# A change to a kernel

A Trainium2 kernel in raw Bass. Each change is traced through the code before it is run; then its result is given, and at the end why.

## The inputs

From the reference program:

~~~python
D_MODEL = 1024
BATCH = 1
SEQ = 128
DEPTH = 2
DEC_BATCH = 1
DEC_SEQ = 256
PAST_LEN = 128
GRID_W = 64
N_EVEN = (DEPTH + 1) // 2
N_ODD = DEPTH // 2
CONV_DIM = 512
CONV_K = 3
POOL_WINDOWS = (2, 4, 8, 16)
N_POOL = 4
POOL_DIM = 512
POOL_GROUP = POOL_DIM // N_POOL
EVEN_IN = 3 * CONV_DIM + POOL_DIM
EVEN_MIX = CONV_DIM + POOL_DIM
N_HEADS = 8
QK_NOPE = 128
QK_ROPE = 64
QK_HEAD = QK_NOPE + QK_ROPE
V_DIM = 128
Q_RANK = 384
KV_RANK = 256
ROPE_THETA = 10000.0
Q_BLOCK = 128
FNET_GROUPS = 4
FNET_GROUP_DIM = 64
FNET_DIM = FNET_GROUPS * FNET_GROUP_DIM
ODD_IN = Q_RANK + KV_RANK + QK_ROPE + FNET_DIM
ODD_MIX = N_HEADS * V_DIM + FNET_DIM
D_FF = 2816
N_EXPERTS = 8
TOP_K = 2
D_FF_EXPERT = 1792
ALPHA = (2 * DEPTH) ** 0.25
BETA = (8 * DEPTH) ** -0.25
LN_EPS = 1e-5
RMS_EPS = 1e-6
kernel_name = "hybrid_diffusion_prefix_trunk_step"
~~~

The reference program's inputs, by name, type and shape:

~~~text
x_prompt: float32 [1, 128, 1024]
x_sample: float32 [1, 256, 1024]
cache_ckv: float32 [1, 1, 128, 256]
cache_kpe: float32 [1, 1, 128, 64]
c: float32 [1, 1024]
c_ctx: float32 [1024]
ada_w: float32 [2, 1024, 6144]
ada_b: float32 [2, 6144]
ln_g: float32 [2, 2, 1024]
ln_b: float32 [2, 2, 1024]
ev_w_in: float32 [1, 1024, 2048]
ev_conv_w: float32 [1, 3, 512]
ev_pool_w: float32 [1, 4, 128, 128]
ev_pool_scale: float32 [1, 512]
ev_w_out: float32 [1, 1024, 1024]
ffn_w_gate: float32 [1, 1024, 2816]
ffn_w_up: float32 [1, 1024, 2816]
ffn_w_down: float32 [1, 2816, 1024]
od_w_in: float32 [1, 1024, 960]
od_q_norm: float32 [1, 384]
od_kv_norm: float32 [1, 256]
od_w_q_b: float32 [1, 384, 1536]
od_w_kv_b: float32 [1, 256, 2048]
od_fnet_w: float32 [1, 256, 256]
od_w_out: float32 [1, 1280, 1024]
moe_router: float32 [1, 1024, 8]
moe_w_gate: float32 [1, 8, 1024, 1792]
moe_w_up: float32 [1, 8, 1024, 1792]
moe_w_down: float32 [1, 8, 1792, 1024]
~~~

## The kernel

This version passes the check below. Parts that the changes do not touch are left out, as marked.

~~~python
from contextlib import ExitStack
import numpy as np
import concourse.bass as bass
from concourse import mybir
F32 = mybir.dt.float32
F32R = mybir.dt.float32r
I32 = mybir.dt.int32
ALU = mybir.AluOpType
ACT = mybir.ActivationFunctionType
AX = mybir.AxisListType
P = 128
D = 1024
KD = D // P
SEQ, DEC, PAST = 128, 256, 128
TOK = SEQ + DEC
NG = TOK // P
DEPTH = 2
CONV = 512
NPOOL = 4
WINDOWS = (2, 4, 8, 16)
FF = 2816
NF = FF // P
NH = 8
NOPE, ROPE, VD = 128, 64, 128
QR, KVR = 384, 256
FG, FGD = 4, 64
# ... lines 27 to 32 left out
LN_EPS, RMS_EPS = 1e-5, 1e-6
SCALE = float((NOPE + ROPE) ** -0.5)
SLOT = 6144
PANEL = SLOT // KD
# ... lines 37 to 44 left out
SCRATCH = 13504
TABLE = 16
def columns(parts):
    at, out = 0, {}
# ... lines 49 to 75 left out
    half = ROPE // 2
# ... lines 77 to 99 left out
        at = 0
# ... lines 101 to 111 left out
        n, at = self.n, self.n % RING
# ... lines 113 to 120 left out
        self.landed, self.used, self.units = [0] * 4, [0] * 4, {}
    def unit(self, name, slot, dmas):
        before = self.used[slot]
        self.landed[slot] += 16 * dmas
        self.used[slot] += 1
        self.units[name] = (slot, self.landed[slot], before)
# ... lines 127 to 133 left out
def plan():
# ... lines 135 to 137 left out
    for name, at in ((("evin", 0), 3), (("ada", 3), 0), (("evin", 1), 1), (("ada", 4), 2), (("evin", 2), 3),
                     (("ada", 5), 0), (("evin", 3), 1), (("ada", 6), 2), (("ada", 7), 3)):
# ... lines 140 to 154 stand in the diff
EV_ORDER = (3, 0, 1, 2)
# ... lines 156 to 158 left out
def build(nc, x_prompt, x_sample, cache_ckv, cache_kpe, c, c_ctx, ada_w, ada_b, ln_g, ln_b, ev_w_in, ev_conv_w,
# ... lines 160 to 163 left out
    with ctx:
# ... lines 165 to 171 left out
        WR = sb("ring", [P, 4, SLOT])
# ... lines 173 to 177 left out
        HT = sb("ht", [P, KD, TOK])
# ... lines 179 to 181 left out
        T = sb("temp", [P, D])
# ... lines 183 to 189 left out
        STG = sb("mod_stage", [P, 2, PANEL])
# ... lines 191 to 193 left out
        SM = sb("small", [P, 112])
        TAB = sb("item_table", [1, 1 + 3 * TABLE], I32)
        PICK = sb("picked_rows", [P, 2], I32)
        SCR = sb("scratch", [P, SCRATCH])
        scratch_at = nc.sbuf_base - 4 * SCRATCH
        PS = ctx.enter_context(nc.psum_tensor("ps", [P, 8, 512], F32))
# ... lines 200 to 202 left out
        ident = cst("ident")
# ... lines 204 to 210 left out
        ZW, UW = SEQ + DEC + 4, SEQ + DEC + 32
        UX, UB, Z, UP, ICNT, SA, SBB, CV, MIX, PW = carve(
            4 * TOK, 4 * TOK, 4 * ZW, 4 * UW, 4 * TOK, UW, UW, ZW, 8 * TOK, 4 * P)
        r4 = lambda a, n: a.rearrange("p (a n) -> p a n", a=n)
        UX, UB, Z, UP, ICNT, MIX, PW = (r4(a, n) for a, n in
# ... lines 216 to 218 left out
        SEGU = ((0, 8, SEQ), (SEQ, SEQ + 24, DEC))
# ... lines 220 to 225 stand in the diff
        KVN = AT[:, 3600:3600 + KVR]
        U, KDUP, QHT, CKT, FNW, GT = (r4(a, n) for a, n in ((U, NG), (KDUP, 4), (QHT, 3), (CKT, 2), (FNW, 2), (GT, 2)))
# ... lines 228 to 235 left out
        at = ring_at + 4 * ESLOTS * 2 * EW
# ... lines 237 to 249 left out
        TW = MS[:, 700:700 + 3 * NE * NG].rearrange("p (e g c) -> p e g c", e=NE, g=NG)
# ... lines 251 to 257 stand in the diff
            f3_ps gt pj_ps pj_a pj_d qrot_ps qp_ready s_ps nmax e_done p_ready pt_ps pt_ready o_ps o_ready
            lgt_ps lgt_sb lg_ps hkt_ps hk d_ready ex_ready m_ready pos_ps tab_ready pos_ready
            gu_ps esil eh t_ps yd ysb mp_ready disp_ps xe_done h_stored y_stored pick_ps pick_sb x_got rows_zero gate_passed y_full mean_ready sq_ready
# ... lines 261 to 267 stand in the diff
# ... lines 268 to 275 left out
        ring, ring_before_ff, pair_base = plan()
        FF_ITERS = (UNITS_FF - 1) // 2
        pieces = Pieces()
        FF_FIRST = [pieces.take(2) for _ in range(4)] + [pieces.take(1)]
# ... lines 280 to 282 left out
        FF_LAST = pieces.take(1)
# ... lines 284 to 311 left out
# ... lines 312 to 318 stand in the diff
        COMBOS = [(h, qt) for h in range(2) for qt in range(NG)]
        NC6 = len(COMBOS)
# ... lines 321 to 327 stand in the diff
# ... lines 328 to 333 left out
        def _(sp):
# ... lines 335 to 385 left out
            def ada(n):
                l, p = divmod(n, NPANEL)
                if n:
                    load(("ada", n), ada_w[l, :, p * PANEL:(p + 1) * PANEL])
                else:
                    dst = slot(("ada", 0)).rearrange("p (k n) -> p k n", k=KD)
                    src = ada_w[0].rearrange("(k p) n -> p k n", p=P)
                    half = PANEL // 2
                    sp.dma_start(dst[:, :, 0:half], src[:, :, 0:half]).then_inc(half_in, 16)
                    sp.dma_start(dst[:, :, half:PANEL], src[:, :, half:PANEL]).then_inc(landed[0], 16)
# ... lines 396 to 405 left out
            for t in range(2):
# ... lines 407 to 417 stand in the diff
                    for c in range(4):
                        ff_gate_up(ff_piece(i * 2 + b, c), i * 2 + (b + 1), c)
# ... lines 420 to 427 stand in the diff
            qb = od_w_q_b[0].rearrange("(k p) (h c) -> p k h c", p=P, h=NH)
            kvb = od_w_kv_b[0].rearrange("(k p) (h c) -> p k h c", p=P, h=NH)
            with sp.Fori(0, NH // 2) as i:
# ... lines 431 to 437 left out
                for k in range(2):
                    sp.dma_start(WR[:, 3, 1152 + 256 * k:1408 + 256 * k].rearrange("p (h c) -> p h c", h=2),
                                 kvb[:, k, two, 0:NOPE]).then_inc(landed[3], 16)
                    sp.dma_start(WR[:, 3, 1664 + 256 * k:1920 + 256 * k].rearrange("p (h c) -> p h c", h=2),
# ... lines 442 to 455 stand in the diff
# ... lines 456 to 484 left out
        def _(pool):
# ... lines 486 to 492 left out
            def ln_params(l, j):
                done = 2 * l + j
# ... lines 495 to 497 left out
                pool.wait_ge(stored, 16 * (done + 1))
                pool.dma_start(LG[:, :], ln_g[l, j].partition_broadcast(P)).then_inc(lnp_in, 16)
                pool.dma_start(LB[:, :], ln_b[l, j].partition_broadcast(P)).then_inc(lnp_in, 16)
# ... lines 501 to 509 stand in the diff
            pool.dma_start(ICNT, pool_inv.partition_broadcast(P)).then_inc(icnt_in, 16)
            pool.dma_start(ROUT[:, :, :], moe_router[0].rearrange("(k p) e -> p k e", p=P)).then_inc(rout_in, 16)
            pool.wait_ge(icnt_in, 16)
            pool.wait_ge(z_pad, 2)
            for g, win in enumerate(WINDOWS):
                pool.wait_ge(u_act, g + 1)
                src, width, step, bufs = UP[:, g, :], UW, 1, (SA, SBB)
# ... lines 517 to 529 left out
            pool.dma_start(token_rows[TOK:TOK + P, :], T[:, :]).then_inc(rows_zero, 16)
            for g in range(NG + 1):
                pool.dma_start(expert_sums[g * P:(g + 1) * P, :], T[:, :]).then_inc(rows_zero, 16)
# ... lines 533 to 541 stand in the diff
            pool.dma_start(FNW, od_fnet_w[0].rearrange("(k p) n -> p k n", p=P)).then_inc(fnw_in, 16)
# ... lines 543 to 555 stand in the diff
            pool.wait_ge(odn, 2)
            pool.dma_start(new_ckv[0, 0], U[:, 0, QR:QR + KVR]).then_inc(kv_out, 16)
            pool.dma_start(new_kpe[0, 0], U[:, 0, QR + KVR:QR + KVR + ROPE]).then_inc(kv_out, 16)
# ... lines 559 to 586 left out
        def _(act):
# ... lines 588 to 596 left out
            act.wait_ge(sc_pad, 1)
            nc.scalar.activation(SC[:, :, 0:2].rearrange("p k c -> p c k"),
                                 COLS[:, 19:35].rearrange("p (c k) -> p c k", c=2), ACT.Silu).then_inc(sc_ready, 1)
# ... lines 600 to 608 stand in the diff
                for q in (0, 1, 2, 3, 5):
                    g, half = divmod(q, 2)
# ... lines 611 to 627 left out
            for t in range(12):
# ... lines 629 to 632 left out
                else:
# ... lines 634 to 636 left out
                    last.then_inc(u_act, 1)
            for g in range(NPOOL):
# ... lines 639 to 652 stand in the diff
                act.wait_ge(ff_h, f + 1)
# ... lines 654 to 667 stand in the diff
                for b in range(2):
                    for c in range(RING):
                        high(ff_piece(i * 2 + b, c), ff_used(i * 2 + b, c))
# ... lines 671 to 693 stand in the diff
# ... lines 694 to 700 left out
            with act.Fori(0, NH // 2) as i:
# ... lines 702 to 704 left out
                for cc in range(NC6 + 2):
                    if cc < NC6:
# ... lines 707 to 710 left out
                        nc.scalar.activation(PB[:, cc % 2, 0:n], PS[:, cc % 2, 0:n], ACT.Exp, scale=SCALE,
                                             bias=SM[:, 104 + cc % 2:105 + cc % 2],
                                             accum_out=SM[:, 106 + cc % 2:107 + cc % 2]).then_inc(e_done, 1)
                    if cc >= 2:
                        b = cc - 2
# ... lines 716 to 722 stand in the diff
            act.wait_ge(kv_out, 32)
            for q in range(2 * NG):
                g, half = divmod(q, 2)
# ... lines 726 to 794 left out
        def _(dve):
# ... lines 796 to 810 left out
            def ada_cols(n):
                l, p = divmod(n, NPANEL)
                k = PANEL // P
                at = l * 6 * KD + p * k
                dve.wait_ge(cols_t, n + 1)
                V.tensor_tensor(MT[:, l, p * k:(p + 1) * k, :], PS[:, 7, 384:384 + 2 * k].rearrange("p (k c) -> p k c", c=2),
                                BCOLS[:, at:at + k].unsqueeze(2).broadcast_to([P, k, 2]), ALU.add).then_inc(cols_done, 1)
            def ada_stage(n):
                dve.wait_ge(mm_a, n + 1)
                if n >= 2:
                    dve.wait_ge(cols_t, n - 1)
                V.tensor_copy(STG[:, n % 2, 0:384], PS[:, 6, 0:384]).then_inc(st_a, 1)
                dve.wait_ge(mm_b, n + 1)
                V.tensor_copy(STG[:, n % 2, 384:768], PS[:, 7, 0:384]).then_inc(st_b, 1)
            def ada_gate(n, bank=6):
                a = slice(2 * (n % 2), 2 * (n % 2) + 2)
                dve.wait_ge(gates_t, n + 1)
                if n >= 2:
                    dve.wait_ge(stored, 16 * (n - 1))
                V.tensor_copy(GS[:, a, :], PS[0:KD, bank, 256 * (n % 2):256 * (n % 2) + 256].rearrange("k (a p) -> k a p", a=2))\
                    .then_inc(gates_out, 1)
            def ada_fold(st, panels):
                l, j = divmod(st, 2)
                dve.wait_ge(cols_done, panels)
                lg, lb = (COLS[:, at + (st - 1) * KD:at + st * KD].unsqueeze(2).broadcast_to([P, KD, 2]) for at in (35, 67))
                shift, scale = (MT[:, l, (3 * j + i) * KD:(3 * j + i + 1) * KD, :] for i in range(2))
                tmp = T[:, 0:2 * KD].rearrange("p (k c) -> p k c", c=2)
                if st == 1:
                    dve.wait_ge(rows_zero, 16 * (NG + 2))
                ch(V.tensor_tensor(tmp, scale, lb, ALU.mult))
                ch(V.tensor_tensor(shift, shift, tmp, ALU.add))
                V.tensor_tensor(scale, scale, lg, ALU.mult).then_inc(mt_ready, 1)
            def ada(group, between={}):
                for n in group:
                    if n > group[0]:
                        ada_cols(n - 1)
                    ada_stage(n)
                    if n in between:
                        between[n]()
                ada_cols(group[-1])
                for n in GATES_AT.get(group[-1], ()):
                    ada_gate(n)
                for st in FOLDS_AT.get(group[-1], ()):
                    ada_fold(st, group[-1] + 1)
            def rsqrt(n, at, count):
                v, r, w = SM[:, at:at + count], SM[:, at + count:at + 2 * count], SM[:, 46:46 + count]
                dve.wait_ge(sd_ready, n)
                ch(V.reciprocal(r, r))
                ch(V.tensor_tensor(w, v, r, ALU.mult))
# ... lines 860 to 866 stand in the diff
                    y = y_of(g)
                    if st:
                        dve.wait_ge(x_full, NG * (st - 1) + g + 1)
                    ch(V.tensor_tensor(T[:, :], y, GB[:, min(g, 1), :], ALU.mult))
                    ch(V.scalar_tensor_tensor(x, x, ALPHA, T[:, :], ALU.mult, ALU.add))
                    for b in range(2):
                        ch(V.bn_stats(SM[:, 16 + 6 * b:22 + 6 * b], X[:, g, b * 512:(b + 1) * 512]))
                    ch(V.bn_aggr(SM[:, 28 + 2 * g:30 + 2 * g], SM[:, 16:28]))
                    V.tensor_scalar(SM[:, 2 * g:2 * g + 1], SM[:, 29 + 2 * g:30 + 2 * g], LN_EPS, None, ALU.add).then_inc(var_ready, 1)
                def normalise(g):
                    x = X[:, g, :]
                    dve.wait_ge(var_ready, n_sd + g)
                    rsqrt(n_sd + g, 2 * g, 1)
                    V.tensor_scalar(x, x, SM[:, 28 + 2 * g:29 + 2 * g], SM[:, 2 * g + 1:2 * g + 2], ALU.subtract, ALU.mult)\
                        .then_inc(ln_x, 1)
                residual(0)
# ... lines 883 to 888 stand in the diff
                    dve.wait_ge(y_ps, NG * st + g + 1)
                    return PS[:, 2 * g:2 * g + 2, :].rearrange("p a n -> p (a n)")
                return y
            def modulate(st):
                l, j = divmod(st, 2)
                dve.wait_ge(mt_ready, st)
                dve.wait_ge(xt_t, 2 * NG * st + 5)
                for k in range(4):
                    last = V.tensor_scalar(HT[:, k, 2 * P:3 * P], PS[:, 4, k * P:(k + 1) * P],
                                           MT[:, l, (3 * j + 1) * KD + k, 1:2], MT[:, l, 3 * j * KD + k, 1:2],
                                           ALU.mult, ALU.add)
                last.then_inc(ht_d, 1)
# ... lines 901 to 925 left out
            for ct in range(4):
# ... lines 927 to 936 left out
                if ct < 2:
                    ada_cols(5 + ct)
                    ada_stage(6 + ct)
# ... lines 940 to 951 stand in the diff
                V.tensor_tensor(WS[:, at, 1, :], RAW[:, at, :], WS[:, at, 0, :].bitcast(F32), ALU.subtract)\
                    .then_inc(lo_done, 1)
            def ff_hidden(f, b):
# ... lines 955 to 958 left out
# ... lines 959 to 966 stand in the diff
                for b in range(2):
                    for c in range(RING):
                        low(ff_piece(i * 2 + b, c))
# ... lines 970 to 1007 stand in the diff
                V.tensor_tensor(x, T[:, 512:768], T[:, 768:1024], ALU.add).then_inc(signal, 1)
            dve.wait_ge(oddc_in, 32)
# ... lines 1010 to 1020 left out
# ... lines 1021 to 1026 stand in the diff
                ch.n = i * per + base
# ... lines 1028 to 1034 left out
                for cc in range(NC6 + 4):
# ... lines 1036 to 1049 left out
                    if cc >= 4:
                        b = cc - 4
                        h, qt = COMBOS[b]
                        dve.wait_ge(o_ps, i * NC6 + b + 1)
# ... lines 1054 to 1063 stand in the diff
            L, EQ, VI, K1, K2, L2, G, G2, M, PMX = (take() for _ in range(10))
# ... lines 1065 to 1078 left out
            best(L, m1, K1)
# ... lines 1080 to 1085 stand in the diff
            ch(V.scalar_tensor_tensor(PMX, PS[:, 0, 0:24].rearrange("p (g e) -> p g e", g=NG), 1.0, M, ALU.add, ALU.mult))
# ... lines 1087 to 1128 left out
            EX, PF, IX, CB, TF = row(320, 16), row(336, 16), row(352, 16), row(370, 256), row(640, 49)
# ... lines 1130 to 1213 left out
            def scaled(g):
                x = X[:, g, :]
                dve.wait_ge(sq_ready, g + 1)
# ... lines 1217 to 1223 stand in the diff
                summed(g)
# ... lines 1225 to 1227 left out
        def _(pe):
            mm, tr = nc.tensor.matmul, nc.tensor.transpose
# ... lines 1230 to 1234 left out
            def ada(group, after=None, between={}):
                for n in group:
                    ada_mm(n, after if n == group[0] else None, n - 1 if n > group[0] else None)
                    if n in between:
                        between[n]()
                ada_turn(group[-1], True)
                for n in GATES_AT.get(group[-1], ()):
                    pe.wait_ge(cols_done, group[-1] + 1)
                    ada_gate(n)
# ... lines 1244 to 1249 stand in the diff
                    if k == 0 and free:
                        release(last, ("ada", n))
# ... lines 1252 to 1265 stand in the diff
                        if (h, k) == (0, 4) and turn is not None:
# ... lines 1267 to 1273 left out
            def ada_gate(n, bank=6):
                l, j = divmod(n, 2)
                for cond in range(2):
                    at = (2 * j + cond) * P
                    last = tr(PS[0:KD, bank, at:at + P], MT[:, l, (3 * j + 2) * KD:(3 * j + 3) * KD, cond], ident)
# ... lines 1279 to 1286 stand in the diff
                    at = q if st else NG * half + g
# ... lines 1288 to 1295 stand in the diff
                pe.wait_ge(ht_d, st + 2)
# ... lines 1297 to 1372 left out
            def last_panel():
                ada_turn(7, True)
                pe.wait_ge(cols_done, 8)
# ... lines 1376 to 1382 stand in the diff
# ... lines 1383 to 1407 left out
            def ff_down(f, b, piece, start=False, stop=False, after=False):
                pe.wait_ge(fh_lo, f + 1)
                pe.wait_ge(lo_done, piece[0] + 1)
                for g in range(NG):
# ... lines 1412 to 1416 left out
                    if stop:
# ... lines 1418 to 1424 stand in the diff
            with pe.Fori(0, FF_ITERS) as i:
                for b in range(2):
# ... lines 1427 to 1429 left out
                    ff_down(f - 1, 1, unit[4])
# ... lines 1431 to 1472 stand in the diff
                cols = slice(f0 + j * P, f0 + (j + 1) * P)
                mm(PS[:, 2 * j, 0:256], U[:, 0, cols], dft("prompt"), start=True, stop=True).then_inc(f1_ps, 1)
# ... lines 1475 to 1477 left out
            for j in range(2):
                pe.wait_ge(fa, 2 * j + 2)
                for lo, n, a in ((0, SEQ, 0), (SEQ, DEC, 256)):
# ... lines 1481 to 1493 stand in the diff
            wv = WR[:, 3, 1664:2176].rearrange("p (k n) -> p k n", k=2)
# ... lines 1495 to 1548 left out
            def attn_ready(k):
                if k == 0:
# ... lines 1551 to 1566 stand in the diff
                        last = tr(PS[:, 0, TOK + g * NE:TOK + (g + 1) * NE], LT[:, g * P:(g + 1) * P], ident[0:NE, 0:NE])
                    last.then_inc(lg_ps, 1)
                g, half = divmod(q, 2)
# ... lines 1570 to 1575 stand in the diff
# ... lines 1576 to 1678 left out
~~~

## The check

Each version is built for the chip and then run in the instruction-level simulator with its race detector on. The run must end, and the outputs must be finite and agree with the reference within bounds. A version can fail by a data race, a semaphore race, a deadlock, NaN or inf, wrong values, a read of memory that it has not written, or a refusal by the build. The simulator fills memory that was never written with NaN and refuses most reads of bytes that still belong to an earlier tile.

## Change 1, to the kernel above

~~~diff
--- before.py
+++ after.py
@@ -140,15 +140,15 @@
         r.unit(name, at, 1)
     r.unit(("evout", 0), 0, 1)
     r.unit(("evout", 1), 1, 1)
-    for n, at in ((8, 2), (9, 3), (10, 1), (11, 2)):
+    for n, at in ((8, 3), (9, 2)):
         r.unit(("ada", n), at, 1)
     before_ff = list(r.used)
-    for name, at in ((("ada", 12), 1), (("odin", 0), 2), (("odin", 1), 3), (("ada", 13), 0)):
+    for name, at in ((("ada", 11), 3), (("ada", 12), 0), (("odin", 0), 1), (("odin", 1), 2), (("ada", 13), 0)):
         r.unit(name, at, 1)
     pair = (list(r.landed), list(r.used))
     for i in range(NH // 2):
         r.unit(("pair", i), 3, PAIR_DMAS)
-    for name, at in ((("odout", 0), 1), (("odout", 1), 2), (("ada", 14), 3), (("ada", 15), 2)):
+    for name, at in ((("odout", 0), 1), (("odout", 1), 2), (("ada", 14), 0), (("ada", 15), 3)):
         r.unit(name, at, 1)
     return r, before_ff, pair
 NROWS = 35 + 2 * 4 * KD
@@ -220,6 +220,7 @@
         SIL, HF = carve(TOK, TOK)
         HFS = nc.alloc_sbuf_tensor_at("sb_split_hidden", [P, 2, 2, TOK], F32R, offset=scratch_at + 4 * 1024)
         HX = AS[:, :].rearrange("p (s k n) -> p s k n", s=2, k=KD)
+        HOME = SCR[:, 2560:2560 + SLOT]
         (U, KDUP, CK, QHT, CKT, KPT, OC, FNW, GT, AT) = carve(
             NG * ODD_IN, 4 * P, KVR, 3 * TOK, 2 * 512, 512, ODD_ROWS.shape[1], 2 * FD, 2 * TOK, 4992)
         DC = AT[:, 2304:2304 + DFT_ROWS.shape[1]]
@@ -251,7 +252,7 @@
         ROWW = MS[:, 780:786].rearrange("p (a c) -> p a c", a=3)
         landed = [sem(f"landed{s}") for s in range(4)]
         used = [sem(f"used{s}") for s in range(4)]
-        names = """sc_pad cst_in rows_in x_in half_in stored lnp_in pw_in icnt_in oddc_in cache_in kvn_in
+        names = """sc_pad cst_in rows_in x_in half_in home_in stored lnp_in pw_in icnt_in oddc_in cache_in kvn_in
             fnw_in rout_in out_done kv_out rows_t cols_ready sc_ready mm_a mm_b st_a st_b cols_t cols_done mt_ready
             xt_t ht_a ht_d u_ps u_act u_dve z_pad mix_conv pp_ready pm_ps mix_pool y_ps var_ready sd_ready ln_x
             g_ps up_ps sil ff_h odi_ps odu ssq odn kd_ready odt_ps odt_a rot_ps kpt_ready f1_ps fa f2_ps ft
@@ -261,7 +262,7 @@
             gates_t gates_out x_full hi_done lo_done w_used hx_hi hx_lo fh_hi fh_lo xe_hi eht_hi eht_lo
             e_hi e_lo e_used dve_chain act_chain pool_chain""".split()
         s = {n: sem(n) for n in names}
-        (sc_pad, cst_in, rows_in, x_in, half_in, stored, lnp_in, pw_in, icnt_in, oddc_in, cache_in, kvn_in,
+        (sc_pad, cst_in, rows_in, x_in, half_in, home_in, stored, lnp_in, pw_in, icnt_in, oddc_in, cache_in, kvn_in,
          fnw_in, rout_in, out_done, kv_out, rows_t, cols_ready, sc_ready, mm_a, mm_b, st_a, st_b, cols_t, cols_done, mt_ready,
          xt_t, ht_a, ht_d, u_ps, u_act, u_dve, z_pad, mix_conv, pp_ready, pm_ps, mix_pool, y_ps, var_ready, sd_ready,
          ln_x, g_ps, up_ps, sil, ff_h, odi_ps, odu, ssq, odn, kd_ready, odt_ps, odt_a, rot_ps, kpt_ready,
@@ -312,7 +313,7 @@
         ff_used = lambda unit, c: unit * RING + (min(c, 3) + 1 if c < 5 else RING - 1)
         FF_LAST_USED = RING * (UNITS_FF - 1) + 1
         GATES_AT = {11: (2,), 15: (3,)}
-        FOLDS_AT = {11: (2,), 14: (3,)}
+        FOLDS_AT = {10: (2,), 14: (3,)}
         MIXER_PANELS = -(-2 * D // PANEL)
         HALF_PANELS = -(-3 * D // (2 * PANEL))
         EV_EARLY = 3
@@ -321,7 +322,7 @@
         def keys(qt):
             return (0, 1) if qt == 0 else (1, 4)
         def slot(name):
-            return WR[:, ring.units[name][0], :]
+            return HOME if name == ("ada", 10) else WR[:, ring.units[name][0], :]
         def wait_unit(eng, name):
             sl, land, _ = ring.units[name]
             eng.wait_ge(landed[sl], land)
@@ -407,11 +408,14 @@
                 load(("evout", t), ev_w_out[0, (1 - t) * 512:(2 - t) * 512, :])
             for n in (8, 9):
                 ada(n)
+            sp.wait_ge(mix_conv, 4)
+            sp.wait_ge(pp_ready, NPOOL)
+            sp.wait_ge(u_act, 12)
+            sp.dma_start(HOME.rearrange("p (k n) -> p k n", k=KD),
+                         ada_w[1, :, 2 * PANEL:3 * PANEL].rearrange("(k p) n -> p k n", p=P)).then_inc(home_in, 16)
             sp.wait_ge(used[0], ring_before_ff[0])
             for c in range(4):
                 ff_gate_up(FF_FIRST[c], 0, c)
-            for n in (10, 11):
-                ada(n)
             ff_down(FF_FIRST[4], 0, 0)
             with sp.Fori(0, FF_ITERS) as i:
                 for b in range(2):
@@ -420,8 +424,11 @@
                     ff_down(ff_piece(i * 2 + b, 4), i * 2 + b, 1)
                     ff_down(ff_piece(i * 2 + b, 5), i * 2 + (b + 1), 0)
             ff_down(FF_LAST, UNITS_FF - 1, 1)
+            sp.wait_ge(up_ps, NF)
+            ada(11)
+            sp.wait_ge(lo_done, FF_LAST[0] + 1)
+            ada(12)
             sp.wait_ge(y_ps, 2 * NG)
-            ada(12)
             for t in range(2):
                 load(("odin", t), od_w_in[0, :, t * 480:(t + 1) * 480])
             ada(13)
@@ -442,14 +449,14 @@
                                  kvb[:, k, two, NOPE:NOPE + VD]).then_inc(landed[3], 16)
             for t in range(2):
                 load(("odout", t), od_w_out[0, t * 640:(t + 1) * 640, :])
+            ada(14)
+            ada(15)
             sp.wait_ge(used[0], ring.used[0])
             for c in range(3):
                 expert_gate_up(e_piece(None, c), 0, 0, c)
-            ada(14)
             sp.wait_ge(used[1], ring.used[1])
             for c in range(3, ESLOTS):
                 expert_gate_up(e_piece(None, c), 0, 0, c)
-            ada(15)
             for g in range(NG):
                 sp.wait_ge(hk, 2 * (g + 1))
                 sp.dma_start(token_rows[g * P:(g + 1) * P, :], HK[:, g, :]).then_inc(h_stored, 16)
@@ -501,9 +508,9 @@
                 pool.dma_start(GB[:, :, :], gate_rows[l, 2 * j:2 * j + 2, :].partition_broadcast(P)).then_inc(lnp_in, 16)
             def gain_bias(done):
                 pool.wait_ge(lnp_in, 48 * (done + 1))
+                pool.wait_ge(ht_d, done + 3)
+                pool.wait_ge(xt_t, 2 * NG * (done + 2))
                 for g in range(NG):
-                    pool.wait_ge(ln_x, NG * done + g + 1)
-                    pool.wait_ge(xt_t, 2 * NG * (done + 1) + 2 * g + 2)
                     ch(pool.tensor_tensor(X[:, g, :], X[:, g, :], LG[:, :], ALU.mult))
                     pool.tensor_tensor(X[:, g, :], X[:, g, :], LB[:, :], ALU.add).then_inc(x_full, 1)
             pool.dma_start(PW, ev_pool_w[0].rearrange("g c d -> c g d")).then_inc(pw_in, 16)
@@ -533,9 +540,10 @@
             store_gate(0)
             ln_params(0, 0)
             store_gate(1)
+            pool.wait_ge(g_ps, 2)
             gain_bias(0)
             ln_params(0, 1)
-            pool.wait_ge(g_ps, 1)
+            pool.wait_ge(st_b, 11)
             pool.dma_start(OC, odd_rows).then_inc(oddc_in, 16)
             pool.dma_start(DC, dft_rows).then_inc(oddc_in, 16)
             pool.dma_start(KVN, od_kv_norm[0].partition_broadcast(P)).then_inc(kvn_in, 16)
@@ -543,13 +551,13 @@
             pool.dma_start(CK, cache_ckv[0, 0]).then_inc(cache_in, 16)
             for b in range(2):
                 pool.dma_start(KDUP[:, 1, b * ROPE:(b + 1) * ROPE], cache_kpe[0, 0]).then_inc(cache_in, 16)
+            gain_bias(1)
             store_gate(2)
-            gain_bias(1)
             ln_params(1, 0)
             for p in range(2 * NG):
                 g, b = divmod(p, 2)
-                if p == 0:
-                    pool.wait_ge(odu, 2 * NG)
+                if b == 0:
+                    pool.wait_ge(odu, 2 * g + 2)
                 last = pool.tensor_copy(KDUP[:, g if g == 0 else g + 1, b * ROPE:(b + 1) * ROPE],
                                         U[:, g, QR + KVR:QR + KVR + ROPE])
             last.then_inc(kd_ready, 1)
@@ -600,9 +608,17 @@
             def sqrt_of(n, at, count):
                 act.wait_ge(var_ready, n)
                 nc.scalar.activation(SM[:, at + count:at + 2 * count], SM[:, at:at + count], ACT.Sqrt).then_inc(sd_ready, 1)
-            def sqrt_ln(n):
+            def sqrt_ln(n, then={}):
                 for g in range(NG):
                     sqrt_of(n + g, 2 * g, 1)
+                    if g in then:
+                        then[g]()
+            def ada_stage(n):
+                act.wait_ge(mm_a, n + 1)
+                act.wait_ge(cols_t, n - 1)
+                nc.scalar.copy(STG[:, n % 2, 0:384], PS[:, 6, 0:384]).then_inc(st_a, 1)
+                act.wait_ge(mm_b, n + 1)
+                nc.scalar.copy(STG[:, n % 2, 384:768], PS[:, 7, 0:384]).then_inc(st_b, 1)
             def modulate(st):
                 l, j = divmod(st, 2)
                 act.wait_ge(mt_ready, st)
@@ -639,14 +655,18 @@
                 act.wait_ge(pm_ps, g + 1)
                 nc.scalar.activation(MIX[:, 4 + g, :], PS[:, 4 + g % 2, 0:TOK], ACT.Identity,
                                      scale=COLS[:, 12 + g:13 + g]).then_inc(mix_pool, 1)
-            sqrt_ln(1)
-            modulate(1)
             def high(piece, used_up):
                 n, at, land = piece
                 act.wait_ge(raw_in[at], land)
                 if used_up is not None:
                     act.wait_ge(w_used, used_up)
                 nc.scalar.copy(WS[:, at, 0, :], RAW[:, at, :]).then_inc(hi_done, 1)
+            def stage_and_first_piece():
+                ada_stage(8)
+                act.wait_ge(used[1], ring_before_ff[1])
+                high(FF_FIRST[0], None)
+            sqrt_ln(1, {1: stage_and_first_piece, 2: lambda: ada_stage(9)})
+            modulate(1)
             def ff_hidden(f, b):
                 act.wait_ge(g_ps, f + 1)
                 nc.scalar.activation(SIL, PS[:, 6, 0:TOK], ACT.Silu).then_inc(sil, 1)
@@ -654,14 +674,13 @@
                 nc.scalar.copy(HFS[:, b, 0, :], HF).then_inc(fh_hi, 1)
             act.wait_ge(ht_d, 3)
             act.wait_ge(ht_a, 7)
+            act.wait_ge(used[3], ring_before_ff[3])
             for k in range(KD):
-                if k == 0:
-                    act.wait_ge(used[3], ring_before_ff[3])
                 nc.scalar.copy(HX[:, 0, k, :], HT[:, k, :]).then_inc(hx_hi, 1)
-            for at in (1, 2):
-                act.wait_ge(used[at], ring_before_ff[at])
-            for c in range(5):
-                high(FF_FIRST[c], None)
+                if k == 5:
+                    act.wait_ge(used[2], ring_before_ff[2])
+                if k % 2:
+                    high(FF_FIRST[(k + 1) // 2], None)
             ff_hidden(0, 0)
             ff_hidden(1, 1)
             with act.Fori(0, FF_ITERS) as i:
@@ -671,23 +690,22 @@
                     ff_hidden(i * 4 + (2 + 2 * b), 0)
                     ff_hidden(i * 4 + (3 + 2 * b), 1)
             high(FF_LAST, FF_LAST_USED)
-            sqrt_ln(4)
+            sqrt_ln(4, {0: lambda: ada_stage(10), 1: lambda: ada_stage(11)})
             modulate(2)
-            for q in range(2 * NG):
-                h, g = divmod(q, NG)
-                act.wait_ge(odi_ps, q + 1)
-                nc.scalar.copy(U[:, g, h * 480:(h + 1) * 480], PS[:, q, 0:480]).then_inc(odu, 1)
-            act.wait_ge(odu, 2 * NG)
             for g in range(NG):
-                for b, (lo, n) in enumerate(((0, QR), (QR, KVR))):
-                    last = nc.scalar.activation(T[:, b * 512:b * 512 + n], U[:, g, lo:lo + n], ACT.Square,
-                                                accum_out=SM[:, 40 + 3 * b + g:41 + 3 * b + g])
-                    act_last = last
-                    if (g, b) != (NG - 1, 1):
-                        act_last.then_inc(act_chain, 1)
-                        act.wait_ge(act_chain, 2 * g + b + 1)
-            act_last.then_inc(ssq, 1)
-            sqrt_of(7, 64, 18)
+                for h in range(2):
+                    act.wait_ge(odi_ps, 2 * g + h + 1)
+                    nc.scalar.copy(U[:, g, h * 480:(h + 1) * 480], PS[:, 2 * g + h, 0:480]).then_inc(odu, 1)
+                act.wait_ge(odu, 2 * g + 2)
+                if g:
+                    act.wait_ge(act_chain, g)
+                nc.scalar.activation(T[:, 256:256 + QR], U[:, g, 0:QR], ACT.Square, accum_out=SM[:, 40 + g:41 + g])\
+                    .then_inc(act_chain, 1)
+                if g:
+                    act.wait_ge(ssq, g)
+                nc.scalar.activation(T[:, 640:640 + KVR], U[:, g, QR:QR + KVR], ACT.Square, accum_out=SM[:, 43 + g:44 + g])\
+                    .then_inc(ssq, 1)
+                sqrt_of(7 + g, 64 + 12 * g, 6)
             for q in range(6):
                 act.wait_ge(odt_ps, q + 1)
                 if q < 3:
@@ -716,7 +734,7 @@
                         n = P * (keys(COMBOS[b][1])[1] - keys(COMBOS[b][1])[0])
                         act.wait_ge(pt_ps, i * NC6 + b + 1)
                         nc.scalar.copy(PTB[:, b % 2, 0:n], PS[:, 2 + b % 2, 0:n]).then_inc(pt_ready, 1)
-            sqrt_ln(8)
+            sqrt_ln(10, {1: lambda: ada_stage(14), 2: lambda: ada_stage(15)})
             modulate(3)
             act.wait_ge(lgt_ps, 1)
             nc.scalar.copy(LT, PS[0:NE, 0, 0:TOK]).then_inc(lgt_sb, 1)
@@ -860,7 +878,7 @@
                 ch(V.tensor_tensor(w, w, r, ALU.mult))
                 ch(V.tensor_scalar(w, w, -0.5, 1.5, ALU.mult, ALU.add))
                 ch(V.tensor_tensor(r, r, w, ALU.mult))
-            def layer_norm(st, n_sd, y_of):
+            def layer_norm(st, n_sd, y_of, then={}):
                 dve.wait_ge(lnp_in, 48 * (st + 1))
                 def residual(g):
                     x = X[:, g, :]
@@ -883,6 +901,8 @@
                 for g in range(1, NG):
                     residual(g)
                     normalise(g - 1)
+                    if g - 1 in then:
+                        then[g - 1]()
                 normalise(NG - 1)
             def y_psum(st):
                 def y(g):
@@ -940,12 +960,12 @@
             ada_cols(7)
             ada_gate(1)
             ada_fold(1, 8)
-            layer_norm(0, 1, y_psum(0))
-            def split_h():
-                for k in range(KD):
-                    dve.wait_ge(hx_hi, k + 1)
-                    V.tensor_tensor(HX[:, 1, k, :], HT[:, k, :], HX[:, 0, k, :].bitcast(F32), ALU.subtract).then_inc(hx_lo, 1)
-            ada(range(8, 12), {8: lambda: modulate(1), 10: split_h})
+            def columns_and_fold(n):
+                ada_cols(n)
+                for st in FOLDS_AT.get(n, ()):
+                    ada_fold(st, n + 1)
+            layer_norm(0, 1, y_psum(0), {1: lambda: ada_cols(8)})
+            modulate(1)
             def low(piece):
                 n, at, _ = piece
                 dve.wait_ge(hi_done, n + 1)
@@ -959,8 +979,14 @@
                 V.tensor_tensor(HF, SIL, PS[:, 7, 0:TOK], ALU.mult).then_inc(ff_h, 1)
                 dve.wait_ge(fh_hi, f + 1)
                 V.tensor_tensor(HFS[:, b, 1, :], HF, HFS[:, b, 0, :].bitcast(F32), ALU.subtract).then_inc(fh_lo, 1)
-            for c in range(5):
-                low(FF_FIRST[c])
+            low(FF_FIRST[0])
+            for k in range(KD):
+                dve.wait_ge(hx_hi, k + 1)
+                V.tensor_tensor(HX[:, 1, k, :], HT[:, k, :], HX[:, 0, k, :].bitcast(F32), ALU.subtract).then_inc(hx_lo, 1)
+                if k == 1:
+                    ada_cols(9)
+                if k % 2:
+                    low(FF_FIRST[(k + 1) // 2])
             ff_hidden(0, 0)
             ff_hidden(1, 1)
             with dve.Fori(0, FF_ITERS) as i:
@@ -970,38 +996,39 @@
                     ff_hidden(i * 4 + (2 + 2 * b), 0)
                     ff_hidden(i * 4 + (3 + 2 * b), 1)
             low(FF_LAST)
-            layer_norm(1, 4, y_psum(1))
+            layer_norm(1, 4, y_psum(1), {0: lambda: columns_and_fold(10), 1: lambda: ada_cols(11)})
             modulate(2)
-            ada([12])
-            dve.wait_ge(odu, 2 * NG)
+            ada_gate(2)
             f0 = QR + KVR + ROPE
-            dve.wait_ge(ssq, 1)
             for g in range(NG):
+                at = 64 + 12 * g
+                dve.wait_ge(odu, 2 * g + 2)
                 for b in range(FG):
-                    at = 6 * (g * FG + b)
-                    ch(V.bn_stats(T[:, at:at + 6], U[:, g, f0 + b * FGD:f0 + (b + 1) * FGD]))
-                    ch(V.bn_aggr(T[:, 100 + at:102 + at], T[:, at:at + 6]))
-            ch(V.tensor_scalar(SM[:, 64:67], SM[:, 40:43], 1.0 / QR, RMS_EPS, ALU.mult, ALU.add))
-            ch(V.tensor_scalar(SM[:, 67:70], SM[:, 43:46], 1.0 / KVR, RMS_EPS, ALU.mult, ALU.add))
-            V.tensor_scalar(SM[:, 70:82], T[:, 101:101 + 72:6], LN_EPS, None, ALU.add).then_inc(var_ready, 1)
-            dve.wait_ge(var_ready, 7)
-            rsqrt(7, 64, 18)
-            for g in range(NG):
-                last = V.tensor_scalar(U[:, g, 0:QR], U[:, g, 0:QR], SM[:, 82 + g:83 + g], None, ALU.mult)
-            last.then_inc(odn, 1)
-            dve.wait_ge(kvn_in, 16)
-            for g in range(NG):
-                last = V.scalar_tensor_tensor(U[:, g, QR:QR + KVR], U[:, g, QR:QR + KVR], SM[:, 85 + g:86 + g], KVN,
-                                              ALU.mult, ALU.mult)
-            last.then_inc(odn, 1)
-            for g in range(NG):
+                    st = 6 * (g * FG + b)
+                    ch(V.bn_stats(T[:, st:st + 6], U[:, g, f0 + b * FGD:f0 + (b + 1) * FGD]))
+                    ch(V.bn_aggr(T[:, 100 + st:102 + st], T[:, st:st + 6]))
+                dve.wait_ge(act_chain, g + 1)
+                ch(V.tensor_scalar(SM[:, at:at + 1], SM[:, 40 + g:41 + g], 1.0 / QR, RMS_EPS, ALU.mult, ALU.add))
+                dve.wait_ge(ssq, g + 1)
+                ch(V.tensor_scalar(SM[:, at + 1:at + 2], SM[:, 43 + g:44 + g], 1.0 / KVR, RMS_EPS, ALU.mult, ALU.add))
+                st = 6 * g * FG
+                V.tensor_scalar(SM[:, at + 2:at + 6], T[:, 101 + st:101 + st + 6 * FG:6], LN_EPS, None, ALU.add)\
+                    .then_inc(var_ready, 1)
+                dve.wait_ge(var_ready, 7 + g)
+                rsqrt(7 + g, at, 6)
+                V.tensor_scalar(U[:, g, 0:QR], U[:, g, 0:QR], SM[:, at + 6:at + 7], None, ALU.mult).then_inc(odn, 1)
+                dve.wait_ge(kvn_in, 16)
+                V.scalar_tensor_tensor(U[:, g, QR:QR + KVR], U[:, g, QR:QR + KVR], SM[:, at + 7:at + 8], KVN,
+                                       ALU.mult, ALU.mult).then_inc(odn, 1)
                 for b in range(FG):
                     j = g * FG + b
                     part = U[:, g, f0 + b * FGD:f0 + (b + 1) * FGD]
-                    last = V.tensor_scalar(part, part, T[:, 100 + 6 * j:101 + 6 * j], SM[:, 88 + j:89 + j],
+                    last = V.tensor_scalar(part, part, T[:, 100 + 6 * j:101 + 6 * j], SM[:, at + 8 + b:at + 9 + b],
                                            ALU.subtract, ALU.mult)
+                if g < NG - 1:
+                    last.then_inc(odn, 1)
             last.then_inc(odn, 1)
-            ada([13])
+            ada([12])
             def rope(x, ps, signal):
                 ch(V.tensor_tensor(T[:, 512:768], x, odc("cos"), ALU.mult))
                 ch(V.tensor_tensor(T[:, 768:1024], ps, odc("sin"), ALU.mult))
@@ -1021,6 +1048,7 @@
             for j in range(2):
                 dve.wait_ge(f3_ps, j + 1)
                 V.tensor_copy(GT[:, j, :], PS[:, j, 0:TOK]).then_inc(gt if j == 0 else o_ready, 1)
+            ada([13])
             per = 2 + NC6 * 2
             base = ch.n
             with dve.Fori(0, NH // 2) as i:
@@ -1054,10 +1082,9 @@
                         V.tensor_copy(HT[:, bass.ds(i * 2 + h, 1), qt * P:(qt + 1) * P],
                                       PS[:, 4 + b % 2:5 + b % 2, 0:P]).then_inc(o_ready, 1)
             ch.n = base + per * (NH // 2)
-            layer_norm(2, 8, y_psum(2))
-            ada([14])
+            layer_norm(2, 10, y_psum(2), {1: lambda: columns_and_fold(14)})
             modulate(3)
-            ada([15])
+            ada_cols(15)
             b3 = lambda a: a.unsqueeze(2).broadcast_to([P, NG, NE])
             cut = iter(range(8, 900, 24))
             take = lambda: MS[:, next(cut) + 4:][:, 0:24].rearrange("p (g e) -> p g e", g=NG)
@@ -1080,6 +1107,7 @@
             ch(V.scalar_tensor_tensor(L2, K1, -1e30, L, ALU.mult, ALU.add))
             best(L2, m2, K2)
             V.tensor_tensor(M, K1, K2, ALU.add).then_inc(m_ready, 1)
+            ada_gate(3, 7)
             V.tensor_tensor(MS[:, 0:3], m2, m1, ALU.subtract).then_inc(d_ready, 1)
             dve.wait_ge(m_ready, 1)
             dve.wait_ge(pos_ps, 1)
@@ -1217,7 +1245,7 @@
                 dve.wait_ge(mean_ready, g + 1)
                 ch(V.tensor_scalar(SM[:, 2 * g:2 * g + 1], SM[:, 20 + g:21 + g], 1.0 / D, LN_EPS, ALU.mult, ALU.add))
                 ch(V.scalar_tensor_tensor(x, x, SM[:, 16 + g:17 + g], LG[:, :], ALU.add, ALU.mult))
-                rsqrt(11 + g, 2 * g, 1)
+                rsqrt(13 + g, 2 * g, 1)
                 V.scalar_tensor_tensor(x, x, SM[:, 2 * g + 1:2 * g + 2], LB[:, :], ALU.mult, ALU.add).then_inc(y_full, 1)
             summed(0)
             for g in range(1, NG):
@@ -1244,6 +1272,8 @@
             def ada_turn(n, free):
                 pe.wait_ge(st_a, n + 1)
                 pe.wait_ge(st_b, n + 1)
+                if n:
+                    pe.wait_ge(cols_done, n)
                 for k in range(PANEL // P):
                     last = mm(PS[:, 7, 384 + 2 * k:386 + 2 * k], STG[:, n % 2, k * P:(k + 1) * P], cst("quarters"),
                               start=True, stop=True)
@@ -1252,14 +1282,17 @@
                 last.then_inc(cols_t, 1)
             def ada_mm(n, after=None, turn=None):
                 w = slot(("ada", n)).rearrange("p (k n) -> p k n", k=KD)
+                if n == 10:
+                    pe.wait_ge(home_in, 16)
+                elif n:
+                    wait_unit(pe, ("ada", n))
                 if n:
-                    wait_unit(pe, ("ada", n))
                     pe.wait_ge(st_a, n)
                 else:
                     pe.wait_ge(half_in, 16)
                 for h in range(2):
                     if h and n:
-                        pe.wait_ge(cols_done, n)
+                        pe.wait_ge(st_b, n)
                     if h and n == 0:
                         wait_unit(pe, ("ada", 0))
                     for k in range(KD):
@@ -1279,8 +1312,8 @@
                 last.then_inc(gates_t, 1)
             def release(ins, name):
                 ins.then_inc(used[ring.units[name][0]], 1)
-            def x_turned(st, after=None):
-                for q in range(2 * NG):
+            def x_turned(st, groups=range(NG)):
+                for q in (2 * g + half for g in groups for half in range(2)):
                     g, half = divmod(q, 2)
                     if half == 0:
                         pe.wait_ge(ln_x, NG * (st - 1) + g + 1) if st else pe.wait_ge(x_in, 32)
@@ -1288,8 +1321,6 @@
                     for b in range(4):
                         k = half * 4 + b
                         last = tr(PS[:, at, b * P:(b + 1) * P], X[:, g, k * P:(k + 1) * P], ident)
-                        if (q, b) == (0, 0) and after:
-                            release(last, after)
                     last.then_inc(xt_t, 1)
             def h_ready(st):
                 pe.wait_ge(ht_a, 5 * st + 2)
@@ -1376,7 +1407,12 @@
                 ada_gate(1)
             project_out([("evout", 0), ("evout", 1)], 4, lambda k: MIX[:, (k + 4) % 8, :], mix_ready, None, {0: last_panel})
             pe.wait_ge(gates_out, 2)
-            ada(range(8, 12), ("evout", 1), {8: lambda: x_turned(1)})
+            ada_mm(8, ("evout", 1))
+            x_turned(1, (0,))
+            ada_turn(8, True)
+            ada_mm(9)
+            x_turned(1, (1, 2))
+            ada_turn(9, True)
             h_ready(1)
             def product(out, left, right, start, stop):
                 (lh, ll), (rh, rl) = left, right
@@ -1418,7 +1454,7 @@
                         last.then_inc(y_ps, 1)
                 if not stop:
                     last.then_inc(w_used, 1)
-            pe.wait_ge(gates_out, 3)
+            pe.wait_ge(cols_done, 10)
             ff_gate_up(0, 0, FF_FIRST[0:4])
             ff_gate_up(1, 1, FF_FIRST[0:4])
             ff_down(0, 0, FF_FIRST[4], start=True, after=True)
@@ -1431,42 +1467,53 @@
                     ff_gate_up(f + 1, 1, unit[0:4])
                     ff_down(f, 0, unit[5], after=True)
             ff_down(NF - 1, 1, FF_LAST, stop=True)
-            x_turned(2)
-            ada([12])
+            ada_mm(10)
+            x_turned(2, (0,))
+            ada_turn(10, False)
+            ada_mm(11)
+            x_turned(2, (1,))
+            ada_turn(11, True)
+            x_turned(2, (2,))
+            pe.wait_ge(cols_done, 12)
+            ada_gate(2)
             h_ready(2)
             for q in range(2 * NG):
-                h, g = divmod(q, NG)
+                g, h = divmod(q, 2)
                 w = slot(("odin", h))[:, 0:3840].rearrange("p (k n) -> p k n", k=KD)
                 if g == 0:
                     wait_unit(pe, ("odin", h))
                 for k in range(KD):
                     last = mm(PS[:, q, 0:480], HT[:, k, g * P:(g + 1) * P], w[:, k, :], start=(k == 0), stop=(k == KD - 1))
-                    if (q, k) == (NG, 0):
+                    if (q, k) == (2 * NG - 1, 0):
                         release(last, ("odin", 0))
                 last.then_inc(odi_ps, 1)
             def latents_turned():
                 pe.wait_ge(odu, 2 * NG)
-                pe.wait_ge(odn, 1)
-                for q in range(3):
-                    for g in range(NG):
+                pe.wait_ge(cache_in, 48)
+                for q in range(2):
+                    tr(PS[:, 3 + q, P:2 * P], CK[:, q * P:(q + 1) * P], ident)
+                for g in range(NG):
+                    pe.wait_ge(odn, 3 * g + 1)
+                    for q in range(3):
                         last = tr(PS[:, q, g * P:(g + 1) * P], U[:, g, q * P:(q + 1) * P], ident)
-                    last.then_inc(odt_ps, 1)
-                pe.wait_ge(cache_in, 48)
-                pe.wait_ge(odn, 2)
-                for q in range(2):
-                    for kg in range(4):
-                        src = CK[:, q * P:(q + 1) * P] if kg == 1 else U[:, max(kg - 1, 0), QR + q * P:QR + (q + 1) * P]
-                        last = tr(PS[:, 3 + q, kg * P:(kg + 1) * P], src, ident)
-                    last.then_inc(odt_ps, 1)
+                        if g == NG - 1:
+                            last.then_inc(odt_ps, 1)
+                    pe.wait_ge(odn, 3 * g + 2)
+                    kg = g + 1 if g else 0
+                    for q in range(2):
+                        last = tr(PS[:, 3 + q, kg * P:(kg + 1) * P], U[:, g, QR + q * P:QR + (q + 1) * P], ident)
+                        if g == NG - 1:
+                            last.then_inc(odt_ps, 1)
                 pe.wait_ge(kd_ready, 1)
                 for kg in range(4):
                     last = tr(PS[:, 5, kg * P:(kg + 1) * P], KDUP[:, kg, :], ident)
                 last.then_inc(odt_ps, 1)
-            ada([13], ("odin", 1), {13: latents_turned})
+            pe.wait_ge(gates_out, 3)
+            ada([12], ("odin", 1), {12: latents_turned})
             pe.wait_ge(oddc_in, 32)
             pe.wait_ge(odt_a, 6)
             mm(PS[:, 6, 0:DEC], odc("rot"), KPT[:, 2 * P:4 * P], start=True, stop=True).then_inc(rot_ps, 1)
-            pe.wait_ge(odn, 3)
+            pe.wait_ge(odn, 3 * NG)
             dl = dft("latent").rearrange("p (k n) -> p k n", k=2)
             f0 = QR + KVR + ROPE
             for j in range(2):
@@ -1481,13 +1528,16 @@
                     mm(PS[:, 4 + j, lo:lo + n], odc("chan_cos"), FA[:, j, a:a + n], start=True, stop=False)
                     last = mm(PS[:, 4 + j, lo:lo + n], odc("chan_nsin"), FA[:, j, a + n:a + 2 * n], start=False, stop=True)
                 last.then_inc(f2_ps, 1)
+            pe.wait_ge(kpt_ready, 1)
+            ada_mm(13)
             pe.wait_ge(fnw_in, 16)
             pe.wait_ge(ft, 2)
             for j in range(2):
                 for k in range(2):
                     last = mm(PS[:, j, 0:TOK], FNW[:, k, j * P:(j + 1) * P], FT[:, k, :], start=(k == 0), stop=(k == 1))
                 last.then_inc(f3_ps, 1)
-            pe.wait_ge(kpt_ready, 1)
+            ada_turn(13, True)
+            pe.wait_ge(cols_done, 14)
             wq = WR[:, 3, 0:768].rearrange("p (k h c) -> p k h c", k=3, h=2)
             wp = WR[:, 3, 768:1152].rearrange("p (k n) -> p k n", k=3)
             wk = WR[:, 3, 1152:1664].rearrange("p (k h c) -> p k h c", k=2, h=2)
@@ -1551,16 +1601,18 @@
                     pe.wait_ge(o_ready, NC6 * NH // 2 + 1)
                     pe.wait_ge(gt, 1)
             project_out([("odout", 0), ("odout", 1)], 5, lambda k: HT[:, k, :] if k < 8 else GT[:, k - 8, :], attn_ready)
-            ada([14], ("odout", 1), {14: lambda: x_turned(3)})
-            ada([15])
+            ada_mm(14, ("odout", 1))
+            x_turned(3, (0,))
+            ada_turn(14, True)
+            ada_mm(15)
+            x_turned(3, (1, 2))
             h_ready(3)
             pe.wait_ge(rout_in, 16)
             for k in range(KD):
                 last = mm(PS[0:NE, 0, 0:TOK], ROUT[:, k, :], HT[:, k, :], start=(k == 0), stop=(k == KD - 1))
             last.then_inc(lgt_ps, 1)
+            ada_turn(15, True)
             for q in range(2 * NG):
-                if q == 5:
-                    pe.wait_ge(gates_out, 4)
                 if q == 1:
                     pe.wait_ge(lgt_sb, 1)
                     for g in range(NG):
@@ -1570,6 +1622,8 @@
                 for b in range(4):
                     last = tr(PS[:, 1 + q, b * P:(b + 1) * P], HT[:, half * 4 + b, g * P:(g + 1) * P], ident)
                 last.then_inc(hkt_ps, 1)
+            pe.wait_ge(cols_done, 16)
+            ada_gate(3, 7)
             pe.wait_ge(m_ready, 1)
             mask = MS[:, 8 + 4 + 8 * 24:8 + 4 + 9 * 24].rearrange("p (g e) -> p g e", g=NG)
             for g in range(NG + 1):
~~~

### Trace

1. Hunks in order.
- plan: panels 8, 9 go to slots 3, 2; 10 leaves the ring; 11 to 3, 12 and 13 to 0, odin to 1 and 2, 14 to 0, 15 to 3.
- HOME = `SCR[:, 2560:2560 + SLOT]`, semaphore `home_in`, FOLDS_AT key 11 becomes 10, `slot` special case.
- sp: HOME load behind mix_conv, pp_ready and u_act; loads of 11, 12, 14, 15 moved.
- pool: `gain_bias` waits, order of gains and stores, odd constants behind `st_b` 11, KDUP per group.
- act: `ada_stage` for 8 to 11, 14, 15; weight splits interleaved; odd norm per group; sqrt bases.
- dve: callbacks in `layer_norm`, per-group odd norm, `ada_gate(3, 7)`, final rsqrt base 13.
- pe: `ada_turn` gains a `cols_done` wait, `ada_mm` half 1 waits `st_b` instead of `cols_done`; x_turned by groups; odin order; latents; panels 13 to 15; gate 3 in bank 7.

2. Ring. Slot 3 holds ada 7 and then ada 8; slot 2 holds ada 6 and then ada 9. `before_ff[3]` therefore includes the release in `ada_turn(8, True)`, and act waits for it before HX is written. `before_ff[2]` includes turn 9, waited at k = 5 before `FF_FIRST[3]`. Pieces 0, 1, 2 need slot 1, whose release rides on `ada_mm(8, ("evout", 1))`. act: sqrt 1, sqrt 2, stage 8, used[1], piece 0, sqrt 3, stage 9. PE needs stage 8 for turn 8 and ln_x of groups 1 and 2 only after mm 9. No cycle.

3. HOME bytes. Even carve: UX 0, UB 1536, Z 3072, UP 4624, ICNT 6288, SA 7824, SBB 8240, CV 8656, MIX 9044, PW 12116. HOME is 2560 to 8704, so MIX and PW are clear. HFS is 1024 to 2560 and ends where HOME starts. The DMA waits for convolution, pooling and all 12 u_act. Where the pooled operand of the pm matmul lives is in left-out lines; this stays undecided.

4. Odd carve over HOME. U takes 0 to 2880, KDUP to 3392, CK to 3648. The pool DMAs wait for `st_b` 11, which act posts after `mm_b` 11, the end of panel 10's matmuls. U is written after modulate(2), later still. Closed.

5. Does the gain touch X too early? `gain_bias(0)` waits for xt_t 12, so all transposes of X at stage 1 are done, and for ht_d 3. `gain_bias(1)` waits for 18 and 4. DVE waits for x_full before the next residual. Closed.

6. Odd norm. var_ready and sd_ready run 7, 8, 9 for g = 0, 1, 2; the next layer norm uses 10, 11, 12 and the last sd_ready 13, 14, 15. SM indices: g = 2 uses 88 to 99, below 104. T: statistics in 0 to 171, squares in 256 to 639 and 640 to 895. odn reaches 3, 6, 9, which matches `3 * NG`. PE's thresholds 3g+1 and 3g+2 follow DVE's issue of QR and then KVR parts. Closed.

7. FF splits. hi_done and lo_done go 1; then 2, 3, 4, 5 after k = 1, 3, 5, 7 on both engines. DVE `ada_cols(9)` at k = 1 needs turn 9, whose inputs come from act's stage 9, earlier on act. Closed.

8. Bank 7 in the modulation panels. The matmul of half 1 writes bank 7, columns 0 to 383 (`ada_stage` reads `PS[:, 7, 0:384]`). The turn writes `PS[:, 7, 384 + 2 * k:386 + 2 * k]`, columns 384 to 395, and DVE's `ada_cols` reads those on all 128 partitions. Before, half 1 had `if h and n: pe.wait_ge(cols_done, n)`, so DVE had finished reading before PE wrote the bank again. Now it is `pe.wait_ge(st_b, n)`.

9. Do the remaining waits order the pair? First trip, n = 1: turn 0 is issued at (h, k) = (0, 4), after st_b 1. DVE starts `ada_cols(0)` at cols_t 1. PE goes on through k = 4 to 7, then half 1 needs st_b 1, already met, and writes bank 7. The new `cols_done` wait in `ada_turn` comes only with turn 1, after half 1 of panel 1 in these groups' next panel. Nothing orders the read of `ada_cols(0)` with that write.

10. Middle trip, n = 9: PE does turn 8, then `ada_mm(9)`. Half 1 needs st_b 9, met before turn 8. DVE reads panel 8's columns only in `{1: lambda: ada_cols(8)}`, after normalise(1), which waits for act's sqrt. PE's waits before half 1 are landed, st_a 9 and st_b 9; none comes from that DVE read. The two can coincide. n = 11 repeats it: `ada_cols(10)` follows normalise(0), while PE passes on st_b 11; `x_turned(2, (1,))` stands after mm 11, so gives no help. n = 15 is the same: `ada_cols(14)` follows normalise(1), and `ada_mm(15)` precedes `x_turned(3, (1, 2))`.

11. Do the disjoint columns close this? By bytes they do: 0 to 383 against 384 to 395, and the next write of 384 onwards waits for cols_done in `ada_turn`. By bank they do not. The Trainium skill's PSUM page says a TensorE write and a VectorE read in one bank and quadrant at the same time collide even at disjoint columns, and that guarding must be by bank. The PE order itself has `pe.wait_ge(cols_done, 10)` before the FF product takes bank 7, guarding that case but not panels 9, 11 and 15.

12. Gate banks. Gate 2 in bank 6 is followed by `gates_out` 3 before `ada([12])`. Gate 3 in bank 7 follows cols_done 16; the hidden states' q = 5 uses bank 6, whose panel 15 stage preceded turn 15. Closed.

13. Slot 3 for ada 11: `up_ps` NF ends the HX reads. Slot 0 for ada 12: lo_done of FF_LAST ends the RAW reads. Panels 12, 13 share slot 0 through the release in turn 12. Turn 13 waits for `cols_done` 13, from DVE's `ada([12])`, before `ada([13])`. Closed.

14. Weighing. Waits resolve, counters match and scratch lifetimes hold in the printed lines. The one fault that stands is the unguarded sharing of bank 7, met first by panel 1's second half and most exposed at panel 9. Byte ranges stay ordered, so a check that looked only at bytes would let it through; the bank conflict counts as a data race. Forecast: the check stops on a PSUM bank 7 conflict between a PE matmul and the DVE column read.

Verdict before the run: it fails with a data race (chance of passing: 42 in 100).

### Result

The version failed with a data race.

~~~text
PsumBankConflict: PSUM bank conflict (core 0): DVE READ(ps) and the earlier PE WRITE(ps) both use PSUM bank 7, partitions 0-31, and nothing orders them: the earlier instruction is PE instruction #37 and engine DVE is only synchronized with PE instructions through #28.
Prior Instruction I-3413 :  PE Matmult out=[dt.float32@ps_set+3584:[[4096, 32], [1, 384]]] in=[dt.float32@sb_ring_set+9600:[[24576, 128], [1, 384]], dt.float32@sb_silu_cond_set+128:[[256, 128], [1, 32]]] start_tensor_calc=False stop_tensor_calc=True tile_size=(128, 32) tile_position=(0, 0) 
Current Instruction I-1873 : DVE TensorTensor wait:S[cols_t]>=1 out=[dt.float32@sb_mod_cols_set:[[192, 128], [1, 12]]] in=[dt.float32@ps_set+3968:[[4096, 128], [1, 12]], dt.float32@sb_mod_bias_set:[[96, 128], [1, 6], [0, 2]]] op=AluOpType.add  update:S[cols_done]++1
~~~

## Trying a fix

Steps 8 to 11 found this. PE instruction #37 is panel 1's second half, `out` at 3584 (bank 7, column 0); DVE reads 12 columns from 3968 (column 384) after `cols_t` 1, which covers PE only through #28. Half 1 must again wait for `cols_done`, which also guards panels 9, 11 and 15.

~~~diff
--- before.py
+++ after.py
@@ -1293,5 +1293,5 @@
                 for h in range(2):
                     if h and n:
-                        pe.wait_ge(st_b, n)
+                        pe.wait_ge(cols_done, n)
                     if h and n == 0:
                         wait_unit(pe, ("ada", 0))
~~~

`cols_done` n follows the DVE column read of panel n - 1, so half 1 can no longer meet it in bank 7. The added risk is a cycle: panels 9, 11 and 15 now wait for callbacks after `normalise(1)`, `normalise(0)` and `normalise(1)`. Their square roots and stages stand earlier on the scalar engine, and the needed transposes precede those panels, so none appears. Hidden faults remain possible at HOME's pooled operand or gate 3 in bank 7, whose later users are left out. Chance of passing: 73 in 100.

The patched version passed the check.

The pass confirms the `cols_done` wait in `ada_mm` for panels 1 to 15 and shows no deadlock from it; the patched version was not run on a chip. It cures the fault and undoes only that line. Given up is the overlap of a second half with the previous column read, at panels 9, 11 and 15 behind a `normalise`. `if n: pe.wait_ge(cols_done, n)` in `ada_turn` is now redundant and could go.

## Why change 1 failed

PSUM is guarded by bank and 32-partition quadrant, as the Trainium skill's PSUM page rules, so disjoint columns do not free PE from waiting for a DVE read. Before the change, `pe.wait_ge(cols_done, n)` ahead of half 1 gave that order. The page measures such an overlap as `PSUM_COLLISION` with mostly wrong read data. Whether the two overlap on a given run was not tested.

The trace in hindsight. Steps 8 to 11 decided it: step 9 names panel 1's second half against `ada_cols(0)`, the pair in the message, and step 11 supplies the bank rule. Step 6 is off in "statistics in 0 to 171": the last `bn_aggr` writes 166 and 167, so the top is 167. Step 10's panels 9, 11 and 15 follow from the same lines, but no run shows them failing, and "most exposed at panel 9" in step 14 is a guess. Step 3 left the pooled operand open on left-out lines. The patched version keeps HOME and its waits and passed, so the check found no race there, though the printed lines still do not show where that operand lives.

To carry over. When a wait that orders two engines' accesses to one PSUM bank is replaced or moved later, check that the new wait still covers every access by the other engine to that bank and quadrant, read or write, not just the columns about to be overwritten. Do this from the first panel on.
